# A change to a kernel

A Trainium2 kernel in raw Bass. Each change is traced through the code before it is run; then its result is given, and at the end why.

## The inputs

From the reference program:

~~~python
D_MODEL = 1024
BATCH = 1
SEQ = 256
DEPTH = 2
GRID_W = 64
CTX_LEN = 256
HEAD_DIM = 64
EPS = 1e-6
NEG = -1e30
FOURIER_WIDTH = D_MODEL // 2
FOURIER_GROUPS = 4
FOURIER_GROUP_CH = FOURIER_WIDTH // FOURIER_GROUPS
WIN_Q_HEADS = (D_MODEL // 2) // HEAD_DIM
WIN_KV_HEADS = 2
WIN_RADIUS = 128
WIN_BLOCK = 128
EV_IN_WIDTH = FOURIER_WIDTH + (WIN_Q_HEADS + 2 * WIN_KV_HEADS) * HEAD_DIM
EV_OUT_WIDTH = FOURIER_WIDTH + WIN_Q_HEADS * HEAD_DIM
NA_HEADS = D_MODEL // HEAD_DIM
NA_KH = 8
NA_KW = 16
ROPE_THETA = 10000.0
ROPE_FREQS = HEAD_DIM // 4
D_FF = ((8 * D_MODEL // 3 + 255) // 256) * 256
N_EVEN = (DEPTH + 1) // 2
N_ODD = DEPTH // 2
DEPTH_2 = 1
N_META = 16
D_HY = 512
HY_GROUPS = 8
HY_SHORT = 3
HY_EMB = 33
HY_BANDS = (HY_EMB - 1) // 2
HY_FFN = 64
HY_TARGET = 1e-2
HY_DECAY_HI = 0.3
HY_DECAY_LO = 1.5
D_RG = 1024
RG_HEADS = 8
RG_HEAD_DIM = D_RG // RG_HEADS
RG_CONV = 4
RG_C = 8.0
PEER_HEADS = 8
N_KEYS = 128
N_EXPERTS = N_KEYS * N_KEYS
D_KEY = 256
def setup_inputs(seed=0):
    out = dict(first_inputs(seed))
    for name, value in second_inputs(seed + 1).items():
        if name != "x":
            out[name + "_2"] = value
    return out
def setup_inputs(seed=0):
    import zlib
    import numpy as np
    out = dict(_drawn_inputs(seed))
    spreads = {}
    factors = {'norm1_g': 5.924,
     'norm2_g': 3.662,
     'ev_q_norm': 8.0,
     'ev_k_norm': 8.0,
     'ev_sink': 8.0,
     'od_q_norm': 8.0,
     'od_k_norm': 8.0,
     'od_rel_bias': 8.0,
     'g_final_2': 24.985,
     'b_gate_2': 54.832,
     'hy_freq_2': 37.477,
     'rg_gate_b_2': 200.0,
     'g_ffn_2': 200.0,
     'meta_2': 8.0,
     'g_mix_2': 8.0,
     'hy_conv_b_2': 8.0,
     'hy_w1_2': 2.699,
     'hy_b1_2': 2.699,
     'hy_w2_2': 2.814,
     'hy_b2_2': 3.702,
     'hy_w3_2': 2.704,
     'hy_b3_2': 3.581,
     'rg_conv_b_2': 64.0,
     'rg_gate_w_2': 18.192,
     'rg_lambda_2': 60.672}
    for name, (base, spread) in spreads.items():
        noise = np.random.default_rng([zlib.crc32(name.encode()), seed]).standard_normal(out[name].shape)
        drawn = base * np.exp(spread * noise) if base else spread * noise
        out[name] = __import__('jax').numpy.asarray(drawn.astype(out[name].dtype))
    for name, factor in factors.items():
        out[name] = (out[name] * factor).astype(out[name].dtype)
    return out
~~~

## The kernel

This version passes the check below. Parts that the changes do not touch are left out, as marked.

~~~python
from contextlib import ExitStack
import numpy as np
import concourse.bass as bass
from concourse import mybir
F32 = mybir.dt.float32
F32R = mybir.dt.float32r
U32 = mybir.dt.uint32
ALU = mybir.AluOpType
ACT = mybir.ActivationFunctionType
AX = mybir.AxisListType.X
P = 128
D = 1024
DC = D // P
L = 256
C = 256
T = L + C
QT = L // P
FF = 2816
FC = FF // P
HD = 64
EPS = 1e-6
NEG = -1e30
META = 16
LT = META + L
HY = 512
HC = HY // P
RC = 8
# ... lines 28 to 42 left out
PARTS = 3
# ... lines 44 to 46 left out
OWNP = 5
# ... lines 48 to 54 left out
SLOT = {}
# ... lines 56 to 60 left out
SPLIT = ("ev_in", "ev_out", "ffn_gu0", "ffn_d0", "od_in", "od_out", "ffn_gu1", "ffn_d1", "w_in2a", "w_in2b", "w_in2c", "w_in2d",
         "rg_out", "w_out2", "wq", "peer0", "peer")
ORD = {}
KIND = []
_n = [0, 0]
for _name, _c in STREAM:
    _k = _name in SPLIT
    ORD[_name] = _n[_k]
# ... lines 69 to 74 stand in the diff
PLACE, LOADS, LAST = [], [], []
_held = {}
for _s, (_k, _o, _name, _i) in enumerate(KIND):
    if _name == "peerx" or _name == "peer" and _i < FIRST + EXTRA:
        _r = (_base + _i % HALF) % RING
    elif _name == "peer":
# ... lines 81 to 142 left out
YH0 = 21568
U0 = 14144
VX0 = 17408
# ... lines 146 to 151 stand in the diff
NE1T0, NGT0 = 39696, 39952
OH10 = 36864
Y0 = 0
GF0 = 2048
FS0 = 3072
Q0, S0, S20, TS0, TI0, TIF0 = 0, 10240, 14336, 18432, 18944, 19456
# ... lines 158 to 162 left out
SMALLS = [("ident", 128), ("ones", 128), ("block", 128), ("perm", 128), ("iota", 128), ("iota16", 16),
# ... lines 164 to 175 left out
RS0 = ST0 + 256
# ... lines 177 to 194 left out
def build(nc, t, out):
    with ExitStack() as ctx:
        small_zone = ctx.enter_context(nc.sbuf_tensor("small_zone", [P, NSMALL], F32))
        ring = ctx.enter_context(nc.sbuf_tensor("weight_ring", [P, RING * 1024], F32))
        with nc.sbuf_tensor("main_zone", [P, TAIL0], F32) as main_zone:
            with nc.sbuf_tensor("tail_zone", [P, SMALL0 - TAIL0], F32) as tail_zone:
                with nc.sbuf_tensor("second_rows", [P, 16 * P], F32) as second_rows:
# ... lines 202 to 210 left out
        with nc.sbuf_tensor("residual_place", [P, H0], F32):
            with nc.sbuf_tensor("act_parts", [P, 2 * DC * T], F32R) as act_parts:
                with nc.sbuf_tensor("ffn_hidden_parts", [P, 2 * FC * T], F32R) as ffn_hidden_parts:
                    with nc.sbuf_tensor("first_w_parts", [P, PARTS * 2 * 1024], F32R) as first_w_parts:
                        pass
                with nc.sbuf_tensor("even_rows_place", [P, OUTP0 - P0], F32):
                    with nc.sbuf_tensor("out_w_parts", [P, PARTS * 2 * 1024], F32R) as out_w_parts:
                        pass
        with nc.sbuf_tensor("attended_place", [P, P0], F32):
            with nc.sbuf_tensor("unused_query_columns", [P, DC * T], F32R) as unused_query_columns:
                pass
        with nc.sbuf_tensor("queries_place", [P, QPARTA0], F32):
            with nc.sbuf_tensor("query_w_parts0", [P, 2048], F32R) as query_w_parts0:
                with nc.sbuf_tensor("keys_ranks_place", [P, QPARTB0 - QPARTA0 - 2048], F32):
                    with nc.sbuf_tensor("query_w_parts1", [P, 2048], F32R) as query_w_parts1:
# ... lines 226 to 231 stand in the diff
                    with nc.sbuf_tensor("merge_parts", [P, 2 * DC * L], F32R) as merge_parts:
                        pass
        with nc.sbuf_tensor("mixer_rows_place", [P, NP0], F32):
            with nc.sbuf_tensor("n0_parts", [P, 2 * DC * LT], F32R) as n0_parts:
                with nc.sbuf_tensor("mixer_gates_place", [P, PARTA0 - NP0 - 2 * DC * LT], F32):
                    with nc.sbuf_tensor("mix_w_parts0", [P, 2048], F32R) as mix_w_parts0:
                        with nc.sbuf_tensor("filter_place", [P, PARTB0 - PARTA0 - 2048], F32):
                            with nc.sbuf_tensor("mix_w_parts2", [P, 2048], F32R) as mix_w_parts2:
                                with nc.sbuf_tensor("residual_rows_place", [P, PARTC0 - PARTB0 - 2048], F32):
                                    with nc.sbuf_tensor("mix_w_parts1", [P, 2048], F32R) as mix_w_parts1:
                                        pass
        ctx.enter_context(nc.sbuf_tensor("gates_place", [P, TAIL0], F32))
        n2_parts = ctx.enter_context(nc.sbuf_tensor("n2_parts", [P, 2 * DC * L], F32R))
        w_parts = ctx.enter_context(nc.sbuf_tensor("w_parts", [P, PARTS * 2 * 1024], F32R))
        a_parts = ctx.enter_context(nc.sbuf_tensor("a_parts", [P, 3 * 2 * L], F32R))
# ... lines 247 to 252 left out
        mwp = [w[:, :].rearrange("p (h n) -> p h n", h=2) for w in (mix_w_parts2, mix_w_parts0, mix_w_parts1)]
        turn = ORD["wq"] % PARTS
        query_parts = {name: [[first, query_w_parts1, mix_w_parts1][(r - turn) % PARTS][:, :].rearrange("p (h n) -> p h n", h=2)
                              for r in range(PARTS)] for name, first in (("wq", query_w_parts0), ("peer0", ahead_w_parts0))}
# ... lines 257 to 262 stand in the diff
        twins = [ctx.enter_context(nc.psum_tensor(f"banks{2 * i}", [P, 1024], F32)) for i in range(4)]
        bank = [twins[i // 2][:, i % 2 * 512:(i % 2 + 1) * 512] for i in range(8)]
        def sem(name):
            return ctx.enter_context(nc.semaphore(name))
        def view(at, *dims, parts=P):
            n = int(np.prod(dims))
            if at >= SMALL0:
                v = small_zone[0:parts, at - SMALL0:at - SMALL0 + n]
            elif at >= TAIL0:
                assert at + n <= SMALL0
                v = tail_zone[0:parts, at - TAIL0:at - TAIL0 + n]
            else:
                assert at + n <= TAIL0
                v = main_zone[0:parts, at:at + n]
            if len(dims) == 2:
                return v.rearrange("p (a b) -> p a b", a=dims[0])
            if len(dims) == 3:
                return v.rearrange("p (a b c) -> p a b c", a=dims[0], b=dims[1])
            if len(dims) == 4:
                return v.rearrange("p (a b c d) -> p a b c d", a=dims[0], b=dims[1], c=dims[2])
            return v
# ... lines 284 to 293 left out
        def par(name, i, parts=P):
            return view(PAR0 + PAR[name] + i, 1, parts=parts)
        ident, ones, block64, perm, iota = (small(n) for n in ("ident", "ones", "block", "perm", "iota"))
# ... lines 297 to 313 left out
        squares_ready = sem("squares_ready")
        sumsq_ready = sem("sumsq_ready")
        std_ready = sem("std_ready")
        rstd_ready = sem("rstd_of_strips_ready")
        rstd_spread = sem("rstd_spread")
        scaled_ready = sem("scaled_ready")
        normed = sem("normed")
        x_ready = sem("x_ready")
        tile_ready = sem("tile_ready")
        tile_free = sem("tile_free")
# ... lines 324 to 357 left out
        dve_chain = sem("dve_chain")
        pool_chain = sem("pool_chain")
# ... lines 360 to 365 stand in the diff
        udft_read = sem("hyena_input_spectrum_read")
        table_in = sem("hyena_split_tables_in")
# ... lines 368 to 374 left out
        scanned = sem("rg_scanned")
# ... lines 376 to 388 left out
        lam_neg = sem("lambda_neg_ready")
        yr_ready = sem("rg_output_ready")
# ... lines 391 to 396 stand in the diff
        ks_copied = sem("key_scores_copied")
        cs_sub = sem("candidate_scores_shifted")
# ... lines 399 to 412 left out
        fin_hi = sem("input_high_parts")
# ... lines 414 to 421 left out
        w_lo = sem("weight_low_parts")
# ... lines 423 to 439 left out
        HR = view(HR0, DC, LT)
        N2 = view(N20, DC, L)
# ... lines 442 to 444 left out
        MG = view(MG0, DC, L)
        u_hi = [rounded(UT0 + HY * tt, HY) for tt in range(3)]
        u_lo = [rounded(UT0 + HY * (3 + tt), HY) for tt in range(2)]
        u_tables = [rounded(UTAB0 + GW * n, GW) for n in range(5)]
# ... lines 449 to 454 stand in the diff
        first_cols = [bank[b][:, 0:16].rearrange("p (j m s) -> p j m s", j=2, m=4) for b in (7, 4)]
        ada_cols = [bank[7][:, 0:32], bank[7][:, 0:96], bank[7][:, 0:64]]
        ada_sums = [view(R0 + 1024, 2, 512), view(R0 + 1024, 2, 512), view(SQ10, 2, 512)]
        ADA_BANKS = [(0, 1), (6, 7), (6, 7)]
        PR = view(PR0, 44, LT)
        norms = [
            dict(src=X, n=T, out=H, sq=view(SQ0, DC, T), layer=0, which=0),
            dict(src=X, n=T, out=H, sq=view(P0, DC, T), layer=0, which=1),
            dict(src=X, n=T, out=H, sq=view(H0, DC, T), layer=1, which=0),
            dict(src=X[:, :, 0:L], n=L, out=H[:, :, 0:L], sq=view(SQ0, DC, L), layer=1, which=1),
            dict(src=HR, n=LT, out=view(RAW0, DC, LT), sq=view(H0, DC, LT), gain="gmix"),
            dict(src=HR[:, :, META:LT], n=L, out=N2, sq=view(SQB0, DC, L), gain="gffn"),
        ]
        meta = view(H0 + DC * LT, DC, META)
        BEFORE = {1: "ev_out", 2: "ffn_d0", 3: "od_out", 4: "ffn_d1", 5: "w_out2"}
        def squared(k, c):
            return sum(DC if j in BEFORE else 1 for j in range(k)) + (c + 1 if k in BEFORE else 1)
# ... lines 472 to 479 left out
        bias = [[view(BIAS0 + (2 * qt + g) * 8 * L, 8, L) for g in range(2)] for qt in range(QT)]
# ... lines 481 to 491 left out
        def evacuated(eng, name, count):
            eng.wait_ge(tile_free, TILE[name] + count)
# ... lines 494 to 540 left out
        def _(pe):
# ... lines 542 to 545 left out
            def bank_of(n, i=None):
                if n >= LB:
                    pe.wait_ge(tile_free, n - LB + 1 if i is None else i * RING + (n - LB + 1))
                return bank[n % LB]
            def project(name, count, rhs, w, start=0, until=None, normed_by=None):
                s0, n0 = SLOT[name], TILE[name]
                def tile(j, i=None):
                    wb = weights(s0 + j, i)
                    o = bank_of(n0 + j, i)
                    for k in range(DC):
                        if j == 0 and normed_by is not None:
                            pe.wait_ge(normed, DC * normed_by + k + 1)
                        mm = pe.matmul(o[:, 0:w], wb[:, k, :], rhs[:, k, :], start=(k == 0), stop=(k == DC - 1))
                        if k == 0:
                            mm.then_inc(blocks_used, 1)
                    mm.then_inc(tile_ready, 1)
# ... lines 562 to 575 left out
            def packed(name, tiles, chunks, rhs, w):
                for m in range(tiles):
                    o = bank_of(TILE[name] + m)
                    for k in range(chunks):
                        b = m * chunks + k
                        if b % 8 == 0:
                            wb = weights(SLOT[name] + b // 8)
# ... lines 583 to 586 left out
            def ada(phase, name, b, row, first, last):
                wb = weights(SLOT[name] + b).rearrange("p k m -> p (k m)")
# ... lines 589 to 611 left out
                                       small("pick")[:, 0:4], start=True, stop=True)
                    mm.then_inc(first_turned, 1)
            EARLY = 18
# ... lines 615 to 629 stand in the diff
                for j in range(4):
                    mm = pe.matmul(bank[5][:, j * w:(j + 1) * w], small("strip")[:, j:j + 1].broadcast_to([P, P]),
                                   rstd[:, 0:w], start=True, stop=True)
                mm.then_inc(rstd_spread, 1)
            def fourier():
# ... lines 635 to 640 left out
                evacuated(pe, "ev_in", 10)
# ... lines 642 to 689 left out
            def v_by_token(h):
                for tt, b in enumerate(VBANKS[h]):
                    if b < LB:
                        pe.wait_ge(tile_free, max(n for n in range(TILE["od_in"] + 16) if n % LB == b) + 1)
                    elif h == 1:
                        pe.wait_ge(vt_copied, 1 + VBANKS[0].index(b) + 1)
                for kb in range(4):
                    wb = split_block(ORD["od_in"] + 16 + 4 * h + kb).rearrange("p h (a k) m -> p h a (k m)", a=2)
# ... lines 698 to 934 left out
            def mix(a, b):
                for m in range(a, b):
                    name, j = MIX[m]
                    wb = split_block(ORD[name] + j, None, mwp)
# ... lines 939 to 947 left out
            def rg_out(a, b):
                for j in range(a, b):
                    wb = split_block(ORD["rg_out"] + j, None, mwp)
# ... lines 951 to 958 left out
            def w_out2_first():
                wb = [split_block(ORD["w_out2"] + j, None, mwp) for j in range(2)]
# ... lines 961 to 971 left out
            def w_out2_tile(j):
                wb = split_block(ORD["w_out2"] + j, None, mwp)
# ... lines 974 to 1021 left out
            rg_out(6, 8)
# ... lines 1023 to 1030 left out
            pe.wait_ge(hyena_done, 1)
            yh = view(YH0, HC, L)
            packed("hy_out", DC, HC, lambda m, k: yh[:, k, :], L)
# ... lines 1034 to 1041 stand in the diff
                pe.wait_ge(keys_in, 16)
                for tt in range(QT):
                    n = QT * g + tt
# ... lines 1045 to 1048 left out
                                       kt_[:, 4 * g + j, :], start=True, stop=True)
                    mm.then_inc(ks_ready, 1)
            def query_first():
# ... lines 1052 to 1079 stand in the diff
            for e in range(AHEAD):
                query_tile("peer0", e)
            evacuated(pe, "peer0", AHEAD)
# ... lines 1083 to 1089 left out
            def extra_step(n):
                x, k = divmod(n, DC)
                wb = weights(SLOT["peerx"] + x) if k == 0 else slot(SLOT["peerx"] + x).rearrange("p (k m) -> p k m", k=8)
# ... lines 1093 to 1134 left out
            def up(e, b, i=None):
                pe.wait_ge(w_lo, B + b + 1 if i is None else i * RING + (B + b + 1))
# ... lines 1137 to 1148 left out
            def spread(e, b, i=None, last=False):
                pe.wait_ge(ea_ready, e + 1 if i is None else i * 3 + (e + 1))
                pe.wait_ge(w_lo, B + b + 1 if i is None else i * RING + (B + b + 1))
# ... lines 1152 to 1179 left out
        def _(act):
            links = [0]
            def link(ins):
                links[0] += 1
                ins.then_inc(act_chain, 1)
                act.wait_ge(act_chain, links[0])
            def square(k, c):
# ... lines 1187 to 1189 left out
                if k == 4:
                    act.activation(norms[4]["sq"][:, c, META:LT], HR[:, c, META:LT] if c >= 3 else X[:, c, 0:L],
                                   ACT.Square).then_inc(squares_ready, 1)
                    return
                act.activation(norms[k]["sq"][:, c, :], norms[k]["src"][:, c, :], ACT.Square).then_inc(squares_ready, 1)
            def ada_copy(phase):
                act.wait_ge(ada_rows, phase + 1)
                for half in range(2):
                    act.activation(ada_sums[phase][:, half, :], bank[ADA_BANKS[phase][half]][:, :],
                                   ACT.Copy).then_inc(ada_rows_copied, 1)
            def norm(k):
                d = norms[k]
                if k not in BEFORE:
                    act.wait_ge(x_in, 32)
                    act.activation(d["sq"], d["src"], ACT.Square).then_inc(squares_ready, 1)
                act.wait_ge(sumsq_ready, k + 1)
                w = d["n"] // 4
                act.activation(rstd[:, 0:w], bank[6][:, 0:w], ACT.Sqrt, bias=small("eps"), scale=1.0 / D).then_inc(std_ready, 1)
                if k == 2:
# ... lines 1209 to 1214 stand in the diff
                        high("ev_in", b)
                for c in range(DC):
# ... lines 1217 to 1222 stand in the diff
                    for a, b, s in halves(d["n"]):
                        shift = MOD[:, d["layer"], 24 * d["which"] + c, s:s + 1]
                        if k == 0:
                            last = act.activation(fin[:, 0, c, a:b], raw[:, c, a:b], ACT.Identity, bias=shift,
                                                  scale=GA[:, 0, 0, c, s:s + 1])
                            continue
                        last = act.activation(fin[:, 0, c, a:b], raw[:, c, a:b], ACT.Identity, bias=shift)
                    last.then_inc(fin_hi, 1)
            def tile(name, j):
                act.wait_ge(tile_ready, TILE[name] + j + 1)
                return bank[(TILE[name] + j) % LB]
            def project_in(l, name, j, first):
                if l == 0 and j == 0:
                    high(name, PARTS - 1)
# ... lines 1237 to 1243 left out
                act.activation(projections[l][:, j, 0:n], b[:, 0:n], ACT.Copy).then_inc(tile_free, 1)
                if j + PARTS < dict(STREAM)[name]:
                    high(name, j + PARTS)
            def qk_root(l, j):
# ... lines 1248 to 1252 left out
                act.activation(view(r_at, w), bank[4 + n % 2][:, 0:w], ACT.Sqrt, bias=small("eps"),
                               scale=1.0 / HD).then_inc(qk_std, 1)
            def v_copy():
                act.wait_ge(qk_ready, 1)
                act.wait_ge(vt_ready, 1)
                act.activation(V[0][:, :, 0, :], bank[2][:, :].rearrange("p (k n) -> p k n", k=4), ACT.Copy).then_inc(vt_copied, 1)
            def v_rows_out(h):
                for tt, b in enumerate(VBANKS[h]):
                    act.wait_ge(v_rows, 4 * h + tt + 1)
                    act.activation(V[1][:, tt, 4 * h:4 * h + 4, :], bank[b][:, :].rearrange("p (a n) -> p a n", a=4),
                                   ACT.Copy).then_inc(vt_copied, 1)
            def attention(l):
                u0 = l * PAIRS
                us = pairs(l)
                for i in range(PAIRS + 2):
# ... lines 1268 to 1273 left out
                    if i < PAIRS:
                        n = keys_of(l, us[i][1])
                        for half in range(2):
# ... lines 1277 to 1279 left out
                            act.activation(e, e, ACT.Exp, bias=stat[:, 1, u:u + 1], accum_out=stat[:, 2, u:u + 1]).then_inc(exp_ready, 1)
                    j = i - 2
                    if 0 <= j < PAIRS:
                        n = keys_of(l, us[j][1]) // P
                        for half in range(2):
# ... lines 1285 to 1287 left out
                            act.activation(att_pt[:, j % 2, half, 0:n], bank[2 + half][:, 0:n * P].rearrange("p (k n) -> p k n", k=n),
                                           ACT.Copy).then_inc(pt_copied, 1)
            def high(name, b, i=None, parts=None, begun=True):
                s, n = SLOT[name] + b, ORD[name] + b
                v = 16 * LOADS[s]
                act.wait_ge(landed[PLACE[s]], v if i is None else i * 16 + v)
                if n >= PARTS and begun:
                    act.wait_ge(parts_begun, n - PARTS + 2 if i is None else i * RING + (n - PARTS + 2))
                parts = fwp if parts is None else parts
                act.activation(parts[n % PARTS][:, 0, :], slot(s), ACT.Copy).then_inc(w_hi, 1)
# ... lines 1298 to 1396 left out
            def split2(a, b):
                for j in range(a, b):
                    cols = mix_cols(j)
                    p = tile(*MIX[j])[:, cols]
                    if j < 8:
                        last = act.activation(PR[:, 12 + j, :], p, ACT.Copy)
                    elif j < 16:
                        last = act.activation(PR[:, 12 + j, cols], p, ACT.Gelu_apprx_tanh)
                    elif j < 28:
                        last = act.activation(PR[:, j - 16, :], p, ACT.Copy)
                    else:
                        o = PR[:, j, cols] if j < 36 else RGATE[:, j - 36, cols]
                        last = act.activation(o, p, ACT.Sigmoid, bias=par("bgate", j - 28))
                    last.then_inc(tile_free, 1)
                    if j + PARTS >= len(MIX):
                        high("rg_out", j + PARTS - len(MIX), None, mwp)
                    elif j not in (15, 33, 37):
                        high_mix(j + PARTS)
            RGATE = view(RGATE0, RC, LT)
            def gate_tiles(d):
                if d == 1:
                    act.wait_ge(scanned, 1)
                for m in range(16):
                    p = tile(f"rg_gate{d}", m)[:, 0:LT]
                    act.activation([RG, IG][m // 8][:, m % 8, :], p, ACT.Sigmoid,
                                   bias=par("rgb", 16 * d + m)).then_inc(tile_free, 1)
            def decays(d, between):
# ... lines 1424 to 1426 left out
                act.activation(RG, RG, ACT.Exp, scale=-1.0).then_inc(decay_ready, 1)
# ... lines 1428 to 1435 left out
            def dft_copy(g):
                act.wait_ge(dft_ready, g + 1)
                act.activation(kspec[:, g, :], bank[4 + g % 2][:, :], ACT.Copy).then_inc(dft_copied, 1)
# ... lines 1439 to 1443 left out
            decays(0, lambda: split2(17, 19))
            split2(19, 20)
            sine(0)
            split2(20, 21)
            mults(0)
            split2(21, 26)
            sine(1)
            split2(26, 34)
            gate_tiles(1)
            high_mix(36)
            split2(34, 36)
            decays(1, lambda: split2(36, 38))
            for g in range(3):
                dft_copy(g)
# ... lines 1458 to 1468 stand in the diff
                               view([YT0, YT0 + HY, YT1, YT1 + HY, YT0 + 2 * HY][n], HY), ACT.Copy).then_inc(y_hi, 1)
            for m in range(DC):
                if m == 6:
                    for tt in range(3):
                        act.wait_ge(ut_ready, tt + 1)
                        rows = P if tt < 2 else 96
                        act.activation(u_hi[tt][0:rows], bank[[6, 7, 3][tt]][0:rows, :], ACT.Copy).then_inc(ut_hi, 1)
                    for n in range(GROUPS):
                        output_high(n)
                p = tile("rg_out", m)
                act.activation(MG[:, m, :], p[:, 0:L], ACT.Copy).then_inc(tile_free, 1)
                if m + PARTS < DC:
                    high("rg_out", m + PARTS, None, mwp)
            for b in range(2):
                high("w_out2", b, None, mwp)
            for m in range(DC):
                if m == DC - 2:
                    high("w_out2", 2, None, mwp)
                act.wait_ge(merged, m + 1)
                act.activation(mgp[:, 0, m, :], MG[:, m, :], ACT.Copy).then_inc(mg_hi, 1)
# ... lines 1489 to 1500 stand in the diff
            def key_scores(g):
                for tt in range(QT):
                    n = QT * g + tt
# ... lines 1504 to 1514 stand in the diff
            key_scores(3)
            high("peer0", PARTS - 1, None, query_parts["peer0"])
            gates = view(0, KEYS, L)
            for e in range(AHEAD):
# ... lines 1519 to 1523 left out
                act.activation(gates[:, e, :], b[:, 0:L], ACT.Gelu_apprx_tanh).then_inc(tile_free, 1)
                if e + PARTS < AHEAD:
                    high("peer0", e + PARTS, None, query_parts["peer0"])
            for n, at in enumerate((E1T0, E2T0, GT0)):
                act.wait_ge(picks_t, n + 1)
                act.activation(view(at, L), bank[n][:, 0:L], ACT.Copy).then_inc(picks_copied, 1)
            act.wait_ge(picks_copied, 3)
            for src, at in ((E1T0, NE1T0), (GT0, NGT0)):
                act.activation(view(at, L), view(src, L), ACT.Copy, scale=-1.0).then_inc(negated, 1)
# ... lines 1533 to 1536 left out
            def first_rows(q):
                if q >= 2:
                    act.wait_ge(gate_psum, q - 1)
                rows = one1[:, 8 * (q % 2) + OWN1:8 * (q % 2) + OWNP, :]
# ... lines 1541 to 1549 left out
            def gates_out(q):
                act.wait_ge(gate_psum, q + 1)
                act.activation(later[:, 8 * q:8 * q + 8, :],
                               twins[q % 2][:, :].rearrange("p (t e) -> p t e", t=8)[:, :, AHEAD:], ACT.Copy).then_inc(gate_kept, 1)
# ... lines 1554 to 1556 left out
            act.wait_ge(w_lo, ORD["peer0"] + AHEAD)
# ... lines 1558 to 1565 left out
            def copy_half(e, i=None):
                n = e + 1 - DONE
                act.wait_ge(eu_ready, n if i is None else i * 3 + n)
                act.activation(view(HALF0 + e % 3 * L, L), bank[e % 3][:, L:2 * L], ACT.Copy).then_inc(half_copied, 1)
# ... lines 1570 to 1602 left out
            def final_root(tt):
                act.wait_ge(yvar_ready, tt + 1)
                act.activation(stat[:, 1, tt:tt + 1], stat[:, 1, tt:tt + 1], ACT.Sqrt, bias=small("eps"),
                               scale=1.0 / D).then_inc(ystd_ready, 1)
# ... lines 1607 to 1612 left out
        def _(dve):
            links = [0]
            def link(ins):
                links[0] += 1
                ins.then_inc(dve_chain, 1)
                dve.wait_ge(dve_chain, links[0])
            def ts(o, a, s1, s2, op0, op1=None):
                if op1 is None:
                    return dve.tensor_scalar(o, a, s1, None, op0)
                return dve.tensor_scalar(o, a, s1, s2, op0, op1)
            def stt(o, a, s, b, op0, op1):
                return dve.scalar_tensor_tensor(out=o, in0=a, scalar=s, in1=b, op0=op0, op1=op1)
            def tt_(o, a, b, op):
                return dve.tensor_tensor(o, a, b, op)
# ... lines 1627 to 1645 left out
                def low_part(c):
                    dve.wait_ge(fin_hi, c + 1)
                    dve.wait_ge(full_ready, c + 1)
                    tt_(fin[:, 1, c, :], full[:, c, :], fin[:, 0, c, :].bitcast(F32), ALU.subtract).then_inc(normed, 1)
# ... lines 1650 to 1670 left out
            def norm(k):
                d = norms[k]
                n = d["n"]
                w = n // 4
                dve.wait_ge(std_ready, k + 1)
                dve.reciprocal(rstd[:, 0:w], rstd[:, 0:w]).then_inc(rstd_ready, 1)
                if k == 4:
                    dve.wait_ge(meta_in, 16)
                    dve.tensor_copy(HR[:, :, 0:META], meta)
                    dve.tensor_copy(HR[:, 0:3, META:LT], X[:, 0:3, 0:L]).then_inc(x_ready, 1)
                    dve.wait_ge(x_ready, 1)
                    low_mix(1)
                dve.wait_ge(rstd_spread, k + 1)
                shift = lambda c, s: MOD[:, d["layer"], 24 * d["which"] + c, s:s + 1]
                def low_part(c):
                    dve.wait_ge(fin_hi, DC * k + c + 1)
                    if k >= 4:
                        x = [n0p, n2p][k - 4]
                        tt_(x[:, 1, c, :], d["out"][:, c, :], x[:, 0, c, :].bitcast(F32), ALU.subtract).then_inc(normed, 1)
                        return
                    for a, b, s in halves(n):
                        last = stt(fin[:, 1, c, a:b], raw[:, c, a:b], shift(c, s),
                                   fin[:, 0, c, a:b].bitcast(F32), ALU.add, ALU.subtract)
                    last.then_inc(normed, 1)
                for c in range(DC):
                    if k >= 4:
                        stt(d["out"][:, c, :], d["src"][:, c, :], par(d["gain"], c), bank[5][:, 0:n],
                            ALU.mult, ALU.mult).then_inc(scaled_ready, 1)
                    else:
                        for a, b, s in halves(n):
                            last = stt(raw[:, c, a:b], d["src"][:, c, a:b], GA[:, d["layer"], d["which"], c, s:s + 1],
                                       bank[5][:, a:b], ALU.mult, ALU.mult)
                        last.then_inc(scaled_ready, 1)
                    if c >= 1:
                        low_part(c - 1)
                    if k == 2 and c == 5:
                        low("od_in", PARTS - 1)
                low_part(DC - 1)
            def tile(name, j):
                dve.wait_ge(tile_ready, TILE[name] + j + 1)
                return bank[(TILE[name] + j) % LB]
# ... lines 1712 to 1803 left out
            def low(name, b, i=None, parts=None):
                s, n = SLOT[name] + b, ORD[name] + b
                dve.wait_ge(w_hi, n + 1 if i is None else i * RING + (n + 1))
                parts = fwp if parts is None else parts
                tt_(parts[n % PARTS][:, 1, :], slot(s), parts[n % PARTS][:, 0, :].bitcast(F32),
                    ALU.subtract).then_inc(w_lo, 1)
# ... lines 1810 to 1917 left out
            def rg_scan(d, part):
                if part == 0:
                    dve.wait_ge(mult_ready, d + 1)
                    first = slice(0, 1) if d == 0 else slice(LT - 1, LT)
# ... lines 1922 to 2016 left out
            link(tt_(HFW, HFW, TG, ALU.add))
            low_mix(41)
            tt_(HFW[:, :, META:LT], HFW[:, :, META:LT], PR[:, 20:28, META:LT], ALU.mult).then_inc(yr_ready, 1)
# ... lines 2020 to 2022 left out
            tt_(yrp[:, 1], HFW[:, :, META:LT], yrp[:, 0].bitcast(F32), ALU.subtract).then_inc(yr_split, 1)
            low_mix(43)
            U = view(U0, 12, LT)
# ... lines 2026 to 2044 stand in the diff
                low("rg_out", b, None, mwp)
            MT = view(MT0, 2, L)
            kspec = view(KF0, GROUPS, HY)
            for tt in range(3):
                dve.wait_ge(ut_hi, tt + 1)
                if tt < 2:
                    tt_(u_lo[tt], bank[6 + tt][:, :], u_hi[tt].bitcast(F32), ALU.subtract).then_inc(ut_split, 1)
                else:
                    tt_(u_hi[2][32:64, :], bank[3][32:64, :], u_hi[2][32:64, :].bitcast(F32), ALU.subtract).then_inc(ut_split, 1)
            def output_low(n):
                dve.wait_ge(y_hi, n + 1)
                y = y_parts[INPUT_GROUPS[n]]
                tt_(y[1], view([YT0, YT0 + HY, YT1, YT1 + HY, YT0 + 2 * HY][n], HY), y[0].bitcast(F32),
                    ALU.subtract).then_inc(y_split, 1)
# ... lines 2059 to 2063 left out
            def combined(reads, at, c, d):
                dve.wait_ge(udft_read, reads)
                tt_(view(at, HY), view(at, HY), view(c, HY), ALU.subtract).then_inc(y_full, 1)
                tt_(view(at + HY, HY), view(at + HY, HY), view(d, HY), ALU.add).then_inc(y_full, 1)
# ... lines 2068 to 2076 left out
            dve.wait_ge(udft_ready, GROUPS)
            dve.wait_ge(y_full, 3)
            tt_(view(YC, HY), bank[4][:, :], kspec[:, 4, :], ALU.mult).then_inc(y_full, 1)
# ... lines 2080 to 2089 stand in the diff
                link(stt(v, v, par("hskip", c), bank[4 + c][:, 0:L], ALU.mult, ALU.add))
# ... lines 2091 to 2096 stand in the diff
            for m in range(DC):
                b = tile("hy_out", m)
                tt_(MT[:, m % 2, :], b[:, 0:L], PR[:, 28 + m, META:LT], ALU.mult).then_inc(tile_free, 1)
                dve.wait_ge(tile_free, TILE["hy_out"] + m + 1)
                tt_(MG[:, m, :], MG[:, m, :], MT[:, m % 2, :], ALU.add).then_inc(merged, 1)
                if m >= 1:
# ... lines 2103 to 2115 stand in the diff
                link(last)
                for j in rows:
                    dve.max_index(idx(j)[:, 0:8], vals(j)[:, 0:8], src(j))
                for j in rows:
                    last = dve.match_replace(rest(j), vals(j)[:, 0:8], src(j), LOWEST)
                link(last)
                for j in rows:
                    last = dve.max(vals(j)[:, 8:16], rest(j))
                link(last)
                for j in rows:
# ... lines 2126 to 2201 left out
            def rows(i=None):
# ... lines 2203 to 2296 left out
        def _(pool):
# ... lines 2298 to 2311 left out
            def attention(l):
                for i, (pair, qt) in enumerate(pairs(l)):
                    if l == 0 and 4 <= i < 8:
# ... lines 2315 to 2318 left out
                        pool.tensor_tensor(fin[:, 1, c, :], FOUR[:, c, :], fin[:, 0, c, :].bitcast(F32),
                                           ALU.subtract).then_inc(four_split, 1)
# ... lines 2321 to 2327 left out
            pool.wait_ge(normed, DC * 3)
            pool.dma_start(view(MASKO0, QT * L), t["mask_odd"][:, :]).then_inc(bias_in, 16)
            for qt in range(QT):
                for qr in range(2):
                    r0 = 3 - (2 * qt + qr)
                    for g in range(2):
                        src = t["rel_bias"][8 * g:8 * g + 8, :, r0 * 64:(r0 + 4) * 64].rearrange("h q k -> q h k")
                        pool.dma_start(bias[qt][g][64 * qr:64 * qr + 64], src).then_inc(bias_in, 16)
# ... lines 2336 to 2356 left out
            pool.dma_start(view(KEYT0, 16 * KEYS), t["keysT"][:, :]).then_inc(keys_in, 16)
            def low(name, b):
                s, n = SLOT[name] + b, ORD[name] + b
# ... lines 2360 to 2365 stand in the diff
                low("peer0", b)
            pool.wait_ge(picks_copied, 3)
# ... lines 2368 to 2404 left out
def tables():
# ... lines 2406 to 2431 left out
    scale = 1 / np.sqrt(P * L)
# ... lines 2433 to 2447 left out
    def rows(m, n):
# ... lines 2449 to 2495 left out
        "rg_out": tiled(x["rg_out_2"][0]), "w_out2": tiled(x["w_out_2"][0]), "wq": tiled(x["peer_wq_2"][0]),
# ... lines 2497 to 2559 left out
~~~

## The check

Each version is built for the chip and then run in the instruction-level simulator with its race detector on. The run must end, and the outputs must be finite and agree with the reference within bounds. A version can fail by a data race, a semaphore race, a deadlock, NaN or inf, wrong values, a read of memory that it has not written, or a refusal by the build. The simulator fills memory that was never written with NaN and refuses most reads of bytes that still belong to an earlier tile.

## Change 1, to the kernel above

~~~diff
--- before.py
+++ after.py
@@ -69,6 +69,7 @@
     for _i in range(_c):
         KIND.append((_k, _n[_k], _name, _i))
         _n[_k] += 1
+EARLY_QUERIES = 4
 HALF = RING // 2
 _base = SLOT["peerx"]
 KEEP = [(_base + HALF + _i) % RING for _i in range(HALF)]
@@ -146,6 +147,7 @@
 RGATE0 = 25024
 MT0 = 14144
 HR0 = 40320
+EARLY0 = 23552
 N20 = 30720
 KEYT0 = 6144
 E1T0, GT0, E2T0 = 38912, 39168, 39424
@@ -226,6 +228,9 @@
                         with nc.sbuf_tensor("expert_inputs_place", [P, QPARTD0 - QPARTB0 - 2048], F32):
                             with nc.sbuf_tensor("ahead_w_parts0", [P, 2048], F32R) as ahead_w_parts0:
                                 pass
+        with nc.sbuf_tensor("rows_ahead_place", [P, EARLY0], F32):
+            with nc.sbuf_tensor("early_parts", [P, 2 * DC * L], F32R) as early_parts:
+                pass
         with nc.sbuf_tensor("conv_rows_place", [P, YRP0], F32):
             with nc.sbuf_tensor("yr_parts", [P, 2 * RC * L], F32R) as yr_parts:
                 with nc.sbuf_tensor("gate_rows_place", [P, MGP0 - YRP0 - 2 * RC * L], F32):
@@ -257,6 +262,7 @@
         n0p = n0_parts[:, :].rearrange("p (h c n) -> p h c n", h=2, c=DC)
         yrp = yr_parts[:, :].rearrange("p (h c n) -> p h c n", h=2, c=RC)
         mgp = merge_parts[:, :].rearrange("p (h c n) -> p h c n", h=2, c=DC)
+        early = early_parts[:, :].rearrange("p (h c n) -> p h c n", h=2, c=DC)
         n2p = n2_parts[:, :].rearrange("p (h c n) -> p h c n", h=2, c=DC)
         wp = [w_parts[:, r * 2048:(r + 1) * 2048].rearrange("p (h n) -> p h n", h=2) for r in range(PARTS)]
         ap_ = a_parts[:, :].rearrange("p (r h n) -> p r h n", r=3, h=2)
@@ -360,6 +366,7 @@
         hres_ready = sem("second_residual_ready")
         vx_ready = sem("hyena_product_ready")
         ut_ready = sem("hyena_input_transposed")
+        middle_tap = sem("middle_tap_ready")
         ut_hi = sem("hyena_input_high_parts")
         ut_split = sem("hyena_input_low_parts")
         udft_ready = sem("hyena_input_spectrum_in_bank")
@@ -391,6 +398,9 @@
         yr_hi = sem("rg_output_high_parts")
         yr_split = sem("rg_output_low_parts")
         merged = sem("merged_ready")
+        early_hi = sem("unscaled_high_parts")
+        early_split = sem("unscaled_low_parts")
+        rstd_kept = sem("rstd_copied")
         mg_hi = sem("merged_high_parts")
         mg_split = sem("merged_low_parts")
         ks_ready = sem("key_scores_ready")
@@ -449,6 +459,7 @@
         inverse = rounded(INV0, 2 * GROUPS, L)
         y_parts = [[rounded(YPART0[2 * g + h], HY) for h in range(2)] for g in range(GROUPS)]
         rstd = view(RS0, T)
+        rstd_rows = view(RS0 + L, L)
         MOD = view(MOD0, 2, 48, 2)
         GA = view(GA0, 2, 2, DC, 2)
         cond = view(CS_0, DC, CONDW)
@@ -615,15 +626,18 @@
             fill = [[(1, name, b, row0 + b // DC, row0 + b // DC == 0, row0 + b // DC == 5)
                      for name, n, row0 in (("ada0b", 32, 0), ("ada1a", 16, 4)) for b in range(n)],
                     [(2, "ada1b", b, b // DC, b // DC == 0, b // DC == 3) for b in range(32)]]
-            def norm(k):
+            def add_squares(k, c):
                 d = norms[k]
                 w = d["n"] // 4
+                pe.wait_ge(squares_ready, squared(k, c))
+                for j in range(4):
+                    mm = pe.matmul(bank[6][32 * j:32 * j + 32, 0:w], ones[:, 0:32], d["sq"][:, c, j * w:(j + 1) * w],
+                                   start=(c == 0), stop=(c == DC - 1), skip_group_check=(k == 5))
+                if c == DC - 1:
+                    mm.then_inc(sumsq_ready, 1)
+            def norm(k):
                 for c in range(DC):
-                    pe.wait_ge(squares_ready, squared(k, c))
-                    for j in range(4):
-                        mm = pe.matmul(bank[6][32 * j:32 * j + 32, 0:w], ones[:, 0:32], d["sq"][:, c, j * w:(j + 1) * w],
-                                       start=(c == 0), stop=(c == DC - 1))
-                mm.then_inc(sumsq_ready, 1)
+                    add_squares(k, c)
             def spread_rstd(k):
                 w = norms[k]["n"] // 4
                 pe.wait_ge(rstd_ready, k + 1)
@@ -1034,8 +1048,7 @@
             w_out2_first()
             for j in range(2, DC):
                 w_out2_tile(j)
-            norm(5)
-            spread_rstd(5)
+                add_squares(5, j - 2)
             q, kt_ = view(Q0, 16, L), view(KEYT0, 16, KEYS)
             def key_scores(g):
                 evacuated(pe, "wq", 4 * g + 4)
@@ -1052,28 +1065,38 @@
                 wb = [split_block(ORD["wq"] + j, None, query_parts["wq"]) for j in range(2)]
                 o = [bank_of(TILE["wq"] + j) for j in range(2)]
                 for k in range(DC):
-                    pe.wait_ge(normed, DC * 5 + k + 1)
+                    pe.wait_ge(early_split, k + 1)
                     for j in range(2):
                         for n, (hw, hx) in enumerate(TERMS):
-                            mm = pe.matmul(o[j][:, 0:L], wb[j][:, hw, k, :], n2p[:, hx, k, :],
+                            mm = pe.matmul(o[j][:, 0:L], wb[j][:, hw, k, :], early[:, hx, k, :],
                                            start=(k == 0 and n == 0), stop=(k == DC - 1 and n == 2))
                             if n == 0 and (j, k) in ((0, 0), (1, DC - 1)):
                                 mm.then_inc(parts_begun, 1)
                         if k == DC - 1:
                             mm.then_inc(tile_ready, 1)
-            def query_tile(name, j):
+                    if k == 0:
+                        add_squares(5, DC - 2)
+                    if k == 2:
+                        add_squares(5, DC - 1)
+                    if k == DC - 2:
+                        spread_rstd(5)
+            def query_tile(name, j, rows=n2p, first=False):
                 wb = split_block(ORD[name] + j, None, query_parts[name])
                 o = bank_of(TILE[name] + j)
                 for k in range(DC):
+                    if first:
+                        pe.wait_ge(normed, DC * 5 + k + 1)
                     for n, (hw, hx) in enumerate(TERMS):
-                        mm = pe.matmul(o[:, 0:L], wb[:, hw, k, :], n2p[:, hx, k, :],
+                        mm = pe.matmul(o[:, 0:L], wb[:, hw, k, :], rows[:, hx, k, :],
                                        start=(k == 0 and n == 0), stop=(k == DC - 1 and n == 2))
                         if k == 0 and n == 0:
                             mm.then_inc(parts_begun, 1)
                 mm.then_inc(tile_ready, 1)
             query_first()
-            for j in range(2, 16):
-                query_tile("wq", j)
+            for j in range(2, EARLY_QUERIES):
+                query_tile("wq", j, early)
+            for j in range(EARLY_QUERIES, 16):
+                query_tile("wq", j, n2p, j == EARLY_QUERIES)
                 if j % 4 == 0 and j >= 4:
                     key_scores(j // 4 - 1)
             key_scores(3)
@@ -1209,6 +1232,9 @@
                     high("od_in", PARTS - 1, begun=False)
                 if k == 4:
                     high_mix(1)
+                if k == 5:
+                    act.wait_ge(rstd_spread, 6)
+                    act.activation(rstd_rows, bank[5][:, 0:L], ACT.Copy).then_inc(rstd_kept, 1)
                 if k == 0:
                     ada_copy(0)
                     for b in range(PARTS - 1):
@@ -1217,6 +1243,8 @@
                     act.wait_ge(scaled_ready, DC * k + c + 1)
                     if k >= 4:
                         act.activation([n0p, n2p][k - 4][:, 0, c, :], d["out"][:, c, :], ACT.Copy).then_inc(fin_hi, 1)
+                        if k == 5 and c in (0, 3, 7):
+                            high("wq", PARTS + (0, 3, 7).index(c), None, query_parts["wq"])
                         continue
                     if k == 0:
                         act.wait_ge(mods_ready, c // 4 + 1)
@@ -1458,11 +1486,21 @@
             mults(1)
             for g in range(3, GROUPS):
                 dft_copy(g)
+            U = view(U0, 12, LT)
+            def middle_taps(chunks):
+                for c in chunks:
+                    last = act.activation(U[:, c, :], PR[:, c, :], ACT.Identity, bias=par("hcb", c), scale=par("hcw", 12 + c))
+                last.then_inc(middle_tap, 1)
             high_mix(40)
-            split2(38, 41)
+            middle_taps(range(4, 8))
+            split2(38, 39)
+            act.wait_ge(scanned, 2)
+            middle_taps(range(8, 12))
+            split2(39, 41)
             act.wait_ge(yr_ready, 1)
             act.activation(yrp[:, 0], view(HFW0, RC, LT)[:, :, META:LT], ACT.Copy).then_inc(yr_hi, 1)
             split2(41, 44)
+            middle_taps(range(4))
             def output_high(n):
                 act.wait_ge(y_full, n + 1)
                 act.activation(y_parts[INPUT_GROUPS[n]][0],
@@ -1489,12 +1527,12 @@
             for c in range(DC):
                 if c + PARTS < DC:
                     high("w_out2", c + PARTS, None, mwp)
-                if c == DC - 1:
-                    for b in range(PARTS - 1):
-                        high("wq", b, None, query_parts["wq"])
+                if c in (4, 5):
+                    high("wq", c - 4, None, query_parts["wq"], begun=False)
                 square(5, c)
+                act.activation(early[:, 0, c, :], HR[:, c, META:LT], ACT.Identity, scale=par("gffn", c)).then_inc(early_hi, 1)
+            high("wq", PARTS - 1, None, query_parts["wq"])
             norm(5)
-            high("wq", PARTS - 1, None, query_parts["wq"])
             q = view(Q0, 16, L)
             act.wait_ge(normed, DC * 6)
             s = view(S0, QT, 4, 512)
@@ -1504,11 +1542,11 @@
                     act.wait_ge(ks_ready, n + 1)
                     act.activation(s[:, tt, g, :], bank[4 + n % 2][:, :], ACT.Copy).then_inc(ks_copied, 1)
             for j in range(16):
-                b = tile("wq", j)
-                last = act.activation(q[:, j, :], b[:, 0:L], ACT.Copy)
-                last.then_inc(tile_free, 1)
+                if j >= EARLY_QUERIES:
+                    b = tile("wq", j)
+                    act.activation(q[:, j, :], b[:, 0:L], ACT.Copy).then_inc(tile_free, 1)
                 name, b = ("wq", j + PARTS) if j + PARTS < 16 else ("peer0", j + PARTS - 16)
-                if j < 15:
+                if PARTS <= j < 15:
                     high(name, b, None, query_parts[name])
                 if j % 4 == 0 and j >= 4:
                     key_scores(j // 4 - 1)
@@ -2026,19 +2064,19 @@
             rg_low = iter(range(RC))
             def tap(step, chunks):
                 for c in chunks:
-                    if step == 0:
-                        last = ts(U[:, c, :], PR[:, c, :], par("hcw", 12 + c), par("hcb", c), ALU.mult, ALU.add)
-                    elif step == 1:
+                    if step == 1:
                         last = stt(U[:, c, 1:LT], PR[:, c, 0:LT - 1], par("hcw", c), U[:, c, 1:LT], ALU.mult, ALU.add)
                     else:
                         last = stt(U[:, c, 0:LT - 1], PR[:, c, 1:LT], par("hcw", 24 + c), U[:, c, 0:LT - 1], ALU.mult, ALU.add)
                 link(last)
-            for step in range(3):
-                tap(step, (8, 9, 10, 11, 4, 5, 6, 7))
-                low("rg_out", next(rg_low), None, mwp)
+            dve.wait_ge(middle_tap, 2)
+            for step, chunks in ((1, (8, 9, 10, 11)), (1, (4, 5, 6, 7)), (2, (8, 9, 10, 11)), (2, (4, 5, 6, 7))):
+                low("rg_out", next(rg_low), None, mwp) if step == 2 or chunks[0] == 4 else None
+                tap(step, chunks)
             VX = view(VX0, HC, LT)
             tt_(VX, U[:, 8:12, :], U[:, 4:8, :], ALU.mult).then_inc(vx_ready, 1)
-            for step in range(3):
+            dve.wait_ge(middle_tap, 3)
+            for step in (1, 2):
                 low("rg_out", next(rg_low), None, mwp)
                 tap(step, range(4))
             for b in rg_low:
@@ -2080,10 +2118,7 @@
             for n in range(2, GROUPS):
                 output_low(n)
             YH = view(YH0, HC, L)
-            for b in range(2):
-                low("w_out2", b, None, mwp)
-            evacuated(dve, "rg_out", DC)
-            link(tt_(MG, MG, view(RGATE0, RC, LT)[:, :, META:LT], ALU.mult))
+            low("w_out2", 0, None, mwp)
             for c in range(HC):
                 dve.wait_ge(conv_ready, c + 1)
                 v = VX[:, c, META:LT]
@@ -2091,6 +2126,9 @@
                 last = tt_(YH[:, c, :], v, U[:, c, META:LT], ALU.mult)
             last.then_inc(hyena_done, 1)
             dve.wait_ge(hyena_done, 1)
+            evacuated(dve, "rg_out", DC)
+            link(tt_(MG, MG, view(RGATE0, RC, LT)[:, :, META:LT], ALU.mult))
+            low("w_out2", 1, None, mwp)
             def merged_low(m):
                 dve.wait_ge(mg_hi, m + 1)
                 tt_(mgp[:, 1, m, :], MG[:, m, :], mgp[:, 0, m, :].bitcast(F32), ALU.subtract).then_inc(mg_split, 1)
@@ -2103,13 +2141,41 @@
                     merged_low(m - 1)
             merged_low(DC - 1)
             low("w_out2", 2, None, mwp)
+            def early_low(m):
+                dve.wait_ge(early_hi, m + 1)
+                evacuated(dve, "w_out2", m + 1)
+                stt(early[:, 1, m, :], HR[:, m, META:LT], par("gffn", m), early[:, 0, m, :].bitcast(F32),
+                    ALU.mult, ALU.subtract).then_inc(early_split, 1)
+            def scale_query(j):
+                b = tile("wq", j)
+                tt_(view(Q0, 16, L)[:, j, :], b[:, 0:L], rstd_rows, ALU.mult).then_inc(tile_free, 1)
+            def last_norm():
+                dve.wait_ge(std_ready, 6)
+                dve.reciprocal(rstd[:, 0:L // 4], rstd[:, 0:L // 4]).then_inc(rstd_ready, 1)
+                dve.wait_ge(rstd_kept, 1)
+                def low_part(c):
+                    dve.wait_ge(fin_hi, DC * 5 + c + 1)
+                    tt_(n2p[:, 1, c, :], N2[:, c, :], n2p[:, 0, c, :].bitcast(F32), ALU.subtract).then_inc(normed, 1)
+                for c in range(DC):
+                    if c < 2:
+                        scale_query(c)
+                    if c == 6:
+                        scale_query(2)
+                    stt(N2[:, c, :], HR[:, c, META:LT], par("gffn", c), rstd_rows, ALU.mult, ALU.mult).then_inc(scaled_ready, 1)
+                    if c >= 1:
+                        low_part(c - 1)
+                low_part(DC - 1)
+                scale_query(3)
             for m in range(DC):
                 if m + PARTS < DC:
                     low("w_out2", m + PARTS, None, mwp)
                 b = tile("w_out2", m)
                 last = tt_(HR[:, m, META:LT], HR[:, m, META:LT], b[:, 0:L], ALU.add)
                 last.then_inc(tile_free, 1)
-            norm(5)
+                if m >= 1:
+                    early_low(m - 1)
+            early_low(DC - 1)
+            last_norm()
             def top(src, rest, vals, idx, rows):
                 for j in rows:
                     last = dve.max(vals(j)[:, 0:8], src(j))
@@ -2360,6 +2426,7 @@
                 pool.wait_ge(w_hi, n + 1)
                 w = query_parts[name][n % PARTS]
                 pool.tensor_tensor(w[:, 1, :], slot(s), w[:, 0, :].bitcast(F32), ALU.subtract).then_inc(w_lo, 1)
+            pool.wait_ge(w_lo, ORD["wq"])
             for b in range(16):
                 low("wq", b)
             for b in range(AHEAD):
~~~

### Trace

**1. Hunks in order.**
- Constants: `EARLY_QUERIES = 4`, `EARLY0 = 23552`.
- `early_parts`: F32R, 2·8·256 = 4096 words, 23552..27648.
- Semaphores: `middle_tap`, `early_hi`, `early_split`, `rstd_kept`. `rstd_rows` is 256 words at RS0+256.
- PE `norm` is split into `add_squares` (bank 6), interleaved with `w_out2_tile` and `query_first`.
- PE: `query_first` and tiles 2, 3 read `early`; tiles 4..15 read `n2p`, with tile 4 waiting on `normed`.
- ACT `norm(5)`: copies bank 5 to `rstd_rows` and issues `high("wq", 3/4/5)`.
- ACT: `middle_taps` replaces DVE tap step 0.
- ACT: wq blocks 0 and 1 are split at c = 4, 5, with early high parts; the query loop copies only j ≥ 4.
- DVE: tap steps 1, 2; the MG gate product moves below `hyena_done`; `early_low`, `scale_query` and `last_norm` are new.
- Pool: waits `w_lo >= ORD["wq"]` before its wq lows.

**2. Middle taps.** U is 12·272 = 3264 words, 14144..17408. ACT calls `middle_taps` for 4..8, 8..12 and 0..4, one increment each, on one engine. DVE waits 2 before chunks 4..11 and 3 before chunks 0..3, so each wait covers its chunks. Is ACT's read of its own PR rows ordered? Rows 0..11 come from `split2` j = 16..27. ACT then waits on `tile_ready` for later tiles, whose PE writes waited in `bank_of` on the older `tile_free` counts, so those writes are complete. What held chunks 4..8 of U before lies in omitted lines. The step-0 formula is unchanged: Identity with scale `hcw` and bias `hcb`. The low-part schedule uses 3 + 2 items of `rg_low`, with the rest drained by `for b in rg_low`.

**3. Gate product moved.** `evacuated(dve, "rg_out", DC)` still precedes `MG *= RGATE`, and both precede the first DVE `tile_free` increment for hy_out. rg_out's ACT increments therefore all come before hy_out's DVE increments. `hyena_done` no longer waits for rg_out, but PE's hy_out blocks still wait in `bank_of`. This is consistent.

**4. Early rows.** Does `early` overwrite RGATE (25024..27200)? ACT's first write follows `square(5, 0)`, which stands after the `mg_hi` loop waiting on `merged`; each merge follows the gate product on DVE. RGATE is therefore dead. `early_low(m)` waits `early_hi >= m+1` and its own `tile_free`, then writes the low part; PE waits `early_split >= k+1`. Mathematically, W·(g·x)·rstd equals W·(g·x·rstd), since rstd is per column; `scale_query` multiplies by `rstd_rows`, so the values agree.

**5. Weight slots and possible cycle.** ACT splits wq 0 at c=4, after w_out2 7, and wq 1 at c=5, keeping `w_hi` in order. wq 2 waits `parts_begun >= ORD+1`, raised at `query_first` (j,k) = (0,0). That needs blocks 0, 1 and `early_split` 1. Pool's lows wait for DVE's w_out2 lows, and DVE issues the last at m=4. Then:
- PE reaches `add_squares(5, 7)` at k=2 and `spread_rstd(5)` at k=6.
- ACT computes the root, DVE the reciprocal, PE the spread, ACT the copy.
- DVE `scale_query(0)` needs tile 0, which PE finishes at k=7.
- ACT c=0 `high("wq", 3)` waits ORD+2, raised at (1,7); c=3 waits ORD+3, tile 2 begun; c=7 waits ORD+4, tile 3 begun.

Tile 2 needs block 2, split before `norm(5)`. Tile 3 needs block 3, split at c=0. No edge points back, so the suspected hang dissolves.

**6. Bank 6 and bank 5.** Each quadrant of bank 6 starts at c=0 and accumulates to c=7. The matmuls between go to projection banks. The Trainium skill's PSUM page says `first_mm` clears only its own bank and written quadrants, so the split accumulation keeps its sums. ACT reads bank 5 after `rstd_spread` 6; key scores write bank 5 much later, after ACT's wq 4 copy or DVE's count.

**7. Who increments `tile_free` for wq?** In the old code ACT did so for all sixteen tiles. Now DVE does it for tiles 0..3 and ACT for 4..15, on one counting semaphore. Let F = TILE["wq"]. DVE's order is: scale_query 0, 1, then c=0..., scale_query(2) at c=6, then `low_part(DC - 1)`, which raises `normed` to 48, and only then `scale_query(3)`. ACT's first wq increment is at j=4, after `act.wait_ge(normed, DC * 6)` and `tile("wq", 4)`, that is `tile_ready >= F+5`.

Is DVE's increment for tile 3 ordered before ACT's for tile 4? PE's tile 4 needs:
- block 4 (ACT and Pool);
- `normed` up to 48, raised before `scale_query(3)`;
- `bank_of(F+4)`, waiting `tile_free >= F+5-LB`. `query_first` holds two tiles at once, so LB ≥ 2 and the count is at most F+3, met by tiles 0..2 alone.

ACT's other waits by then (`parts_begun`, `landed`, `normed`) do not name tile 3's release either. So nothing orders them.

**8. The wait that this spoils.** After `query_tile("wq", 4, ...)` PE runs `key_scores(0)`, whose first line is `evacuated(pe, "wq", 4 * g + 4)`: `tile_free >= F+4`. Tiles 0, 1, 2 give F+3. The fourth increment may be DVE's for tile 3 or ACT's for tile 4, so two different increments can meet the wait. If ACT's arrives first, PE reads the query rows starting at `q[:, 0]` up to `q[:, 3]` while DVE may still be writing `q[:, 3, :]`. The later bank reuse of tile 3 has the same hole. In real timing DVE starts tile 3's product as soon as `normed` is 48, and PE then still has a whole tile of matmuls, so values would normally be right; the order is by speed only.

**9. Other mixed hand-overs.** w_out2's eight DVE increments precede DVE's wq ones in program order. `w_lo` from DVE to Pool is guarded by the new `pool.wait_ge(w_lo, ORD["wq"])`. That guard is the one `tile_free` lacks between DVE and ACT.

**10. Weighing.** The one fault found is the unordered pair of `tile_free` increments, wq 3 on DVE and wq 4 on ACT, both able to satisfy PE's wait in `key_scores(0)`. It exists in the ordering on every schedule, so a race detector should report it as a semaphore race; the data race on `q[:, 3, :]` is its consequence. No deadlock or value error was found. The forecast is failure by a semaphore race.

Verdict before the run: it fails with a semaphore race (chance of passing: 14 in 100).

### Result

The version failed with a semaphore race.

~~~text
SemaphoreRace: Activation (I-12363) increments semaphore 131:tile_free from 250 to 251 and is not ordered after PE (I-7606)'s wait for it >= 250, which can be met by DVE (I-15481) (incremented it to 250) and also by this update: on hardware the wait may pass after either.
~~~

## Trying a fix

Steps 7 and 8 found this fault. With F = TILE["wq"] = 246, PE's wait for 250 is `evacuated(pe, "wq", 4 * g + 4)` in `key_scores(0)`; DVE's `scale_query(3)` gives 250, and ACT's copy of tile 4 gives 251. ACT must be ordered behind DVE's fourth release.

~~~diff
--- before.py
+++ after.py
@@ -1543,4 +1543,6 @@
                     act.activation(s[:, tt, g, :], bank[4 + n % 2][:, :], ACT.Copy).then_inc(ks_copied, 1)
             for j in range(16):
+                if j == EARLY_QUERIES:
+                    evacuated(act, "wq", EARLY_QUERIES)
                 if j >= EARLY_QUERIES:
                     b = tile("wq", j)
~~~

ACT's first wq increment now follows all four of DVE's, so it is ordered after every increment that PE's wait for 250 counts, and `q[:, 3, :]` is written before the key scores read it. The wait needs only tile 3 and DVE's `scale_query(3)`, neither of which needs ACT's copy of tile 4, so no cycle appears. The remaining risk is a second fault in the reused places, such as the early query rows, whose former contents rest on left-out lines. Chance of passing: 79 in 100.

The patched version passed the check.

The run confirms that the added wait is enough: no semaphore race was reported and no second fault appeared in the reused places. It was not run on a chip. The patch cures the fault; ACT's copy of tile 4, and what ACT does after it, now waits for DVE's scaling of tile 3. Issuing `scale_query(3)` before `low_part(DC - 1)` is another place to mend; no run tested it.

## Why change 1 failed

The rule, settled from the tools' source: an increment that a wait for at least a count did not count is safe when it is ordered after the wait, or after the increments that the wait counted.

On a chip, engines synchronise only through semaphores (the Trainium skill, architecture page), so PE could read `q[:, 3, :]` unfinished. Whether the timing ever allows it was not run. Before the change ACT alone released all sixteen tiles, in its own order.

The trace in hindsight. The forecast before the first run was right; steps 7 and 8 decided it.

Step 8 claims too much in "PE then still has a whole tile of matmuls". Tile 4 is called with `first` true and waits `normed` at `DC * 5 + k + 1` for each k. Only k = 7 waits for 48, so as few as 3 of its 24 matmuls may remain, followed by ACT's copy.

Step 7 misstates DVE's order in "scale_query 0, 1, then c=0...". In `last_norm` the call `scale_query(c)` stands inside the loop, so the product for c = 0 is issued between `scale_query(0)` and `scale_query(1)`. The place of `scale_query(3)`, on which the fault rests, is given rightly.

Step 8's reading range of `key_scores(0)` and step 6's "projection banks" rest on left-out lines. As the patched version differs by one wait and passed, the check raised no objection to what steps 2 to 6 and 9 describe.

To carry over. When a change splits the releases of one counting semaphore between two engines, check each wait for at least a count near the hand-over. Every increment that the wait does not count, but that could meet it in place of one it counts, must be ordered after the wait, or after the increments that it counts. Ordering the second engine's first increment after the first engine's last is one way to get this.
